# A change to a kernel

A Trainium2 kernel in raw Bass. Each change is traced through the code before it is run; then its result is given, and at the end why.

## The inputs

From the reference program:

~~~python
D_MODEL = 1024
BATCH = 1
SEQ = 256
DEPTH = 2
N_META = 16
HEAD_DIM = 64
A_Q_HEADS = D_MODEL // HEAD_DIM
A_KV_HEADS = A_Q_HEADS // 4
IDX_HEADS = 8
IDX_DIM = 64
B_HEADS = D_MODEL // HEAD_DIM
D_FF = 4 * D_MODEL
BLOCK = 128
TOPK_MAX = 256
ROPE_THETA = 10000.0
EPS = 1e-6
N_A = DEPTH // 2
N_B = DEPTH - N_A
A_Q_W = A_Q_HEADS * HEAD_DIM
A_KV_W = A_KV_HEADS * HEAD_DIM
IDX_Q_W = IDX_HEADS * IDX_DIM
A_SPLITS = (A_Q_W, A_Q_W + A_KV_W, A_Q_W + 2 * A_KV_W,
            A_Q_W + 2 * A_KV_W + IDX_Q_W, A_Q_W + 2 * A_KV_W + IDX_Q_W + IDX_DIM)
A_IN_W = A_SPLITS[-1] + IDX_HEADS
B_W = B_HEADS * HEAD_DIM
KV_IN_W = 2 * B_W + B_HEADS
N_MIXERS = 2
N_CONV_LAYERS = (DEPTH + N_MIXERS - 1) // N_MIXERS
N_ATTN_LAYERS = DEPTH // N_MIXERS
CONV_WIDTH = 3
ATT_HEADS = 8
ATT_HEAD_DIM = D_MODEL // (2 * ATT_HEADS)
Q_BLOCK = 128
PEER_HEADS = 8
PEER_KEYS = 128
PEER_N_EXPERTS = PEER_KEYS * PEER_KEYS
PEER_TOPK = 16
PEER_QK_DIM = 256
PEER_HALF = PEER_QK_DIM // 2
def setup_inputs(seed=0):
    out = dict(first_inputs(seed))
    for name, value in second_inputs(seed + 1).items():
        if name != "x":
            out[name + "_2"] = value
    return out
def setup_inputs(seed=0):
    import zlib
    import numpy as np
    out = dict(_drawn_inputs(seed))
    spreads = {}
    factors = {'a_q_gain': 8.0,
     'a_k_gain': 8.0,
     'kv_norm': 6.09,
     'kv_k_gain': 8.0,
     'b_q_gain': 8.0,
     'attn_subln_g_2': 23.29}
    for name, (base, spread) in spreads.items():
        noise = np.random.default_rng([zlib.crc32(name.encode()), seed]).standard_normal(out[name].shape)
        drawn = base * np.exp(spread * noise) if base else spread * noise
        out[name] = __import__('jax').numpy.asarray(drawn.astype(out[name].dtype))
    for name, factor in factors.items():
        out[name] = (out[name] * factor).astype(out[name].dtype)
    return out
~~~

## The kernel

This version passes the check below. Parts that the changes do not touch are left out, as marked.

~~~python
import math
from contextlib import ExitStack
import numpy as np
import concourse.bass as bass
from concourse import mybir
F32 = mybir.dt.float32
F32R = mybir.dt.float32r
U32 = mybir.dt.uint32
ALU = mybir.AluOpType
ACT = mybir.ActivationFunctionType
AX = mybir.AxisListType
P = 128
D = 1024
KC = D // P
SEQ = 256
N_META = 16
T = SEQ + N_META
FF = 4 * D
HD = 64
# ... lines 20 to 48 left out
ROWS = [(0, N_META), (N_META, P), (N_META + P, P)]
# ... lines 50 to 64 left out
    at = 0
# ... lines 66 to 74 left out
    at = 0
# ... lines 76 to 81 left out
def build(nc, xT_in, w_stream, wf_in, ada_w, tab_in, vec_in, alibi_in, subkeys, experts, lam_in, subln_in, out):
    ctx = ExitStack()
    with ctx:
        def sb(name, shape, dt=F32):
            return ctx.enter_context(nc.sbuf_tensor(name, shape, dt))
        def sem(name):
            return ctx.enter_context(nc.semaphore(name))
        def twin(name, shape, at):
            return nc.alloc_sbuf_tensor_at(name, shape, F32R, offset=at)
        at = -(-nc.sbuf_base // 32) * 32
# ... lines 92 to 104 left out
        at = -(-nc.sbuf_base // 32) * 32
        hT = sb("hT", [P, KC, T])
        hTl = twin("hTl", [P, KC, T], at)
        hfT = aside("hfT", [P, KC, P], at)
        xnt = aside("xnt", [P, KC, P], at + 4 * D)
        at = -(-nc.sbuf_base // 32) * 32
        hTh = sb("hTh", [P, KC, T], F32R)
# ... lines 112 to 121 left out
        negsel_r = sb("negsel_r", [P, 16], F32R)
# ... lines 123 to 127 left out
        banks = [ctx.enter_context(nc.psum_tensor(f"bank{i}", [P, TILE_N], F32)) for i in range(8)]
        def carve(start):
            at = [start]
            def take(*shape, dt=F32):
                n = int(np.prod(shape))
# ... lines 133 to 135 left out
                if dt is U32:
# ... lines 137 to 144 left out
        def arena_twin(name, shape, start):
            return twin(name, shape, arena_at + 4 * start)
# ... lines 147 to 153 left out
        h1l = arena_twin("h1l", [P, 32, T], m.at[0])
        h1T = m(32, T)
        h1h = arena_twin("h1h", [P, 32, T], m.at[0])
# ... lines 157 to 161 left out
        vA = m(3, 256)
# ... lines 163 to 179 left out
        kvl = arena_twin("kvl", [P, KC, T], m.at[0])
        kvT = m(KC, T)
        m = carve(ATT)
        smB, pB = m(2, 4, T), m(3, 4, T)
# ... lines 184 to 192 stand in the diff
        kvh = arena_twin("kvh", [P, KC, T], m.at[0])
        m(KC, T)
        att_sm, att_p = [smA, smB], [pA, pB]
        m = carve(max(after_a, m.at[0]))
# ... lines 197 to 237 left out
        zcl = arena_twin("zcl", [P, KC, SEQ], m.at[0])
        zcT = m(KC, SEQ)
        zch = arena_twin("zch", [P, KC, SEQ], 4 * KC * SEQ)
# ... lines 241 to 255 left out
        lam4 = m(4, HD)
        lprod = m(2, HD)
# ... lines 258 to 269 left out
        ident, ones = table("ident"), table("ones")
# ... lines 271 to 280 left out
        hn_hi, hn_split, kv_hi, kv_split = sem("hn_hi"), sem("hn_split"), sem("kv_hi"), sem("kv_split")
        ot_split, h1_hi, h1_split = sem("ot_split"), sem("h1_hi"), sem("h1_split")
        mod_hi, mod_split, zc_hi, zc_split = sem("mod_hi"), sem("mod_split"), sem("zc_hi"), sem("zc_split")
        lin_done = sem("lin_done")
# ... lines 285 to 291 stand in the diff
        s_done, sm_done, nmx_done, exp_done = sem("s_done"), sem("sm_done"), sem("nmx_done"), sem("exp_done")
        p_scaled, pt_done, pt_copied, pt_copied2, pv_done = (
            sem("p_scaled"), sem("pt_done"), sem("pt_copied"), sem("pt_copied2"), sem("pv_done"))
        ot_done, ot_copied = sem("ot_done"), sem("ot_copied")
# ... lines 296 to 299 left out
        fz_done, fln_done, c_ready = sem("fz_done"), sem("fln_done"), sem("c_ready")
# ... lines 301 to 332 left out
            return before(layer, n, lambda r: r + 1)
        def copies(layer, n):
            return before(layer, n, lambda r: min(r + 1, 2))
        def copies2(layer, n):
# ... lines 337 to 342 stand in the diff
        LAM_AT = 3 * PK
        Q_BANK = (0, 2, 6, 0)
        block = ctx.enter_context(nc.Block())
        @block.sync
# ... lines 347 to 362 left out
        def _(pool):
# ... lines 364 to 368 left out
            def split_lo(g, c):
                pool.wait_ge(hi_done, CPT * g + c + 1)
                nc.gpsimd.tensor_tensor(wlo[:, g % 2, c], wring[:, g % 2, c], whi[:, c].bitcast(F32), ALU.subtract).then_inc(lo_done, 1)
# ... lines 372 to 392 left out
        def _(pe):
            mm = nc.tensor.matmul
            def parts(hi, lo, n0, n1):
                return lambda kc: (hi[:, kc, n0:n1], lo[:, kc, n0:n1])
            def wparts(g, kc, c0, c1):
                if c1 - c0 <= P:
                    c, cols = c0 // P, slice(c0 % P, c0 % P + c1 - c0)
                    return whi[:, c, kc, cols], wlo[:, g % 2, c, kc, cols]
                cs = slice(c0 // P, c1 // P)
                return whi[:, cs, kc], wlo[:, g % 2, cs, kc]
            def mm3(dst, a, b, start, stop):
                mm(dst, a[0], b[0], start=start, stop=False)
                mm(dst, a[0], b[1], start=False, stop=False)
                return mm(dst, a[1], b[0], start=False, stop=stop)
# ... lines 407 to 421 left out
            def norm_sums(i, n0):
                for kc in range(KC):
                    pe.wait_ge(sq_ready, 8 * i + kc + 1)
                    last = mm(banks[4][:, 0:T - n0], ones[:, 0:P], sqT[:, kc, n0:T], start=kc == 0, stop=kc == KC - 1)
                last.then_inc(ss_ready, 1)
            def attention(layer):
                N = N_QUADS[layer]
                def scores(n):
                    r, x = quads[layer][n]
                    q0, nq = ROWS[r]
                    w = q0 + nq
                    at = quad_no(layer, n)
                    if layer == 0:
                        for half in range(2):
                            for b in range(4):
                                if n and half == 0:
                                    pe.wait_ge(sm_done, 4 * (at - 1) + b + 1)
                                g = slice(32 * b, 32 * b + 32)
                                last = mm(banks[b][0:nq, 0:w], qA[g, 2 * x + half, q0:w], kA[g, half, 0:w], start=half == 0,
                                          stop=half == 1)
                                if half:
                                    last.then_inc(s_done, 1)
                    else:
                        for b in range(4):
                            if n:
                                pe.wait_ge(sm_done, 4 * (at - 1) + b + 1)
                            g = slice(64 * (b % 2), 64 * (b % 2) + 64)
                            mm(banks[b][0:nq, 0:w], qB[g, 2 * x + b // 2, q0 - N_META:w - N_META], kB[g, 2 * x + b // 2, 0:w],
# ... lines 450 to 466 stand in the diff
                            pe.wait_ge(pt_copied2, copies2(layer, n))
                        for b in range(4):
                            last = nc.tensor.transpose(banks[4 + kt][0:nk, b * P:b * P + nq],
                                                       att_p[layer][0:nq, n % 3, b, k0:k0 + nk], ident[0:nq, 0:nq])
# ... lines 471 to 474 left out
                        pe.wait_ge(pt_copied2, copies2(layer, n + 1))
                def values_a(r):
                    nq = ROWS[r][1]
# ... lines 478 to 503 stand in the diff
                        scores(n)
                    if 2 <= n < N + 2:
                        turn(n - 2)
# ... lines 507 to 518 left out
            def ada_reduce(b):
# ... lines 520 to 522 left out
                for n in range(24):
                    last = mm(banks[5][:, n:n + 1], ada_acc[:, b % 2, n // 8, n % 8 * P:(n % 8 + 1) * P],
                              ones[:, 0:1], start=True, stop=True)
                last.then_inc(ada_red, 1)
            def mlp(layer, n0):
                n = T - n0
                g0 = G_W1[layer]
                rhs = parts(hTh, hTl, n0, T)
# ... lines 531 to 566 left out
            h_all = parts(hTh, hTl, 0, T)
            chunk(G_KI, 0, banks[0][:, 0:T], h_all, after(hn_split, 0))
            chunk(G_KI, 1, banks[1][:, 0:T], h_all)
            for r in (1, 2):
                q0, nq = ROWS[r]
                rows(G_KI, 2 * P, IDX_HEADS, banks[2][:, 8 * (r - 1):8 * r], parts(hTh, hTl, q0, q0 + nq), 1)
            pe.wait_ge(ki_roped, 1)
            chunk(G_QI, 0, banks[0][:, 0:T], h_all)
            chunk(G_QI, 1, banks[1][:, 0:T], h_all)
            pe.wait_ge(wi_ready, 1)
            chunk(G_QI, 2, banks[2][:, 0:T], h_all)
            chunk(G_QI, 3, banks[3][:, 0:T], h_all)
            pe.wait_ge(qi_roped, 1)
            chunk(G_KV, 0, banks[0][:, 0:T], h_all)
            chunk(G_KV, 1, banks[1][:, 0:T], h_all)
            pe.wait_ge(qi_roped, 2)
            for r, (q0, nq) in enumerate(ROWS):
                dst = banks[2][0:nq, 0:256] if r == 0 else banks[3][:, 256 * (r - 1):256 * r]
                rows(G_KV, 2 * P, 256, dst, parts(hTh, hTl, q0, q0 + nq), 0 if r == 0 else 1)
            def pair_sums(n):
# ... lines 587 to 589 left out
                mm(banks[4 + n % 2][:, 0:T], table("block32"), sq_pair[:, n % 2, 0], start=True, stop=False)
                mm(banks[4 + n % 2][:, 0:T], table("block32"), sq_pair[:, n % 2, 1], start=False,
# ... lines 592 to 594 left out
            for n in range(2 * IDX_HEADS):
                r, h = 1 + n // IDX_HEADS, n % IDX_HEADS
                q0, nq = ROWS[r]
# ... lines 598 to 603 left out
                mm(bank, qiA[g, 2 * (h // 4) + 1, q0:w], kiA[g, 1, 0:w], start=False, stop=True).then_inc(logit_done, 1)
            pe.wait_ge(logit_relu, 2 * IDX_HEADS)
            for n in range(4):
# ... lines 607 to 609 left out
                elif n == 1:
                    pe.wait_ge(v_ready, 3)
# ... lines 612 to 620 left out
            pe.wait_ge(ot_split, 6)
# ... lines 622 to 664 left out
            for n in range(12):
                x, half, r = n // 6, n // 3 % 2, n % 3
                q0, nq = ROWS[r]
# ... lines 668 to 682 left out
            pe.wait_ge(v_ready, 7)
            pe.wait_ge(c_ready, 1)
            pe.wait_ge(ident_ready, 2)
            attention(1)
            pe.wait_ge(ot_split, 14)
# ... lines 688 to 748 left out
            def mixer_parts(t):
# ... lines 750 to 765 left out
                for h in range(A_HEADS + 3):
                    if h < A_HEADS:
                        for p in range(2):
# ... lines 769 to 772 left out
                            mm(banks[4 + p][:, 0:w], dq[g, h], dk[g, h, 0:w], start=True, stop=True).then_inc(d_s, 1)
# ... lines 774 to 851 left out
            pq_in = parts(hTh, hTl, 0, SEQ)
            early = 0
            for h in range(PEER_HEADS + 1):
# ... lines 855 to 860 left out
                if h:
# ... lines 862 to 867 left out
                    for t in range(2):
                        for x in range(2):
                            last = mm(banks[4 + y % 2][:, (2 * t + x) * P:(2 * t + x + 1) * P],
# ... lines 871 to 895 left out
        def _(act):
            af = nc.scalar.activation
            seq = [0]
            def link(ins):
                seq[0] += 1
                ins.then_inc(act_seq, 1)
                act.wait_ge(act_seq, seq[0])
            def split_hi(g, c, free=0, p=0):
# ... lines 904 to 906 left out
                nc.scalar.copy(whi[:, c], wring[:, g % 2, c]).then_inc(hi_done, 1)
# ... lines 908 to 910 left out
            def hi_parts(dst, src, n0, n1, ready, done, at):
                for kc in range(KC):
                    act.wait_ge(ready, at + kc + 1)
                    nc.scalar.copy(dst[:, kc, n0:n1], src[:, kc, n0:n1]).then_inc(done, 1)
# ... lines 915 to 929 left out
            def attention(layer):
                N = N_QUADS[layer]
                def out_hi(n):
                    r, x = quads[layer][n]
                    q0, nq = ROWS[r]
                    if layer == 0:
                        units = [(2 * r + u, slice(4 * u, 4 * u + 4)) for u in range(2)] if x == 3 else []
                    else:
# ... lines 938 to 945 stand in the diff
                        q0, nq = ROWS[r]
                        w = q0 + nq
                        act.wait_ge(nmx_done, quad_no(layer, n) + 1)
                        if n >= 3:
                            act.wait_ge(pt_done, turns(layer, n - 2))
                        for b in range(4):
                            af(att_p[layer][0:nq, n % 3, b, 0:w], att_sm[layer][0:nq, n % 2, b, 0:w], ACT.Exp,
                               scale=HD ** -0.5 if layer == 0 else 1.0, bias=att_nmx[0:nq, n % 2, b:b + 1],
                               accum_out=att_sum[0:nq, n % 2, b:b + 1]).then_inc(exp_done, 1)
                    if 2 <= n < N + 2:
                        r, x = quads[layer][n - 2]
                        nq = ROWS[r][1]
# ... lines 958 to 964 stand in the diff
                                   ptA[r].rearrange("p k (g j) q -> p k g j q", g=4)[0:nk, kt, :, x, 0:nq])
                            nc.scalar.copy(dst, src).then_inc(pt_copied, 1)
                    if n >= 3:
                        out_hi(n - 3)
            def relus(layer, n):
                g0 = G_W1[layer]
                def hidden_hi(p, m):
                    act.wait_ge(h1_done, p * (2 * CPT) + (32 * layer + m + 1))
                    at = bass.ds(p * (2 * CPT) + m, 1)
                    nc.scalar.copy(h1h[:, at, 0:n], h1T[:, at, 0:n]).then_inc(h1_hi, 1)
# ... lines 975 to 994 left out
            nc.scalar.copy(ident_r[:, :], ident).then_inc(ident_ready, 1)
            nc.scalar.copy(negsel_r[:, :], table("negsel")).then_inc(ident_ready, 1)
            split_his(0)
            norm_root(0, 0)
            hi_parts(hTh, hT, 0, T, hn_ready, hn_hi, 0)
# ... lines 1000 to 1003 left out
            nc.scalar.mul(wiA, banks[2][:, 0:16], IDX_HEADS ** -0.5 * HD ** -0.5).then_inc(wi_ready, 1)
# ... lines 1005 to 1008 left out
            nc.scalar.copy(wfh[:, :, :], wf[:, :, :]).then_inc(wf_hi, 1)
            def pair_squares(n, g, c, b):
# ... lines 1011 to 1013 left out
                link(af(sq_pair[:, n % 2, 0], banks[b][:, 0:T], ACT.Square))
# ... lines 1015 to 1021 left out
                   bias=vcol("eps", eps)).then_inc(pair_rt, 1)
            pair_squares(0, G_KV, 0, 0)
            split_hi(3, 0)
            split_hi(3, 1)
# ... lines 1026 to 1031 stand in the diff
            pair_root(0, T, 1.0 / HD, 0)
            for n in range(2 * IDX_HEADS):
                w = sum(ROWS[1 + n // IDX_HEADS])
                act.wait_ge(logit_done, n + 1)
# ... lines 1036 to 1038 left out
            for n in range(1, 5):
                g, c = G_Q + (n - 1) // 2, 2 * ((n - 1) % 2)
                if n >= 2:
                    pair_root(n - 1, T, 1.0 / HD, 0)
# ... lines 1043 to 1045 left out
            pair_root(4, T, 1.0 / HD, 0)
# ... lines 1047 to 1050 left out
            hi_parts(hTh, hT, 0, T, hn_ready, hn_hi, 8)
# ... lines 1052 to 1055 left out
            hi_parts(hTh, hT, 0, T, hn_ready, hn_hi, 24)
# ... lines 1057 to 1072 left out
            link(af(fz[0:16, 1], banks[6][0:16, 0:T], ACT.Abs, bias=vcol("f_bias")[0:16]))
            af(fz[0:16, 0], banks[6][0:16, 0:T], ACT.Identity, bias=vcol("f_bias")[0:16]).then_inc(fz_done, 1)
            link(af(fz[0:16, 2], fz[0:16, 1], ACT.Exp, scale=-1.0))
            af(fz[0:16, 2], fz[0:16, 2], ACT.Ln, bias=ones[0:16, 0:1]).then_inc(fln_done, 1)
            for n in range(8, 16):
                head_chunk(n, G_BQ, qB, "gain_bq")
# ... lines 1079 to 1084 stand in the diff
                for r, (q0, nq) in enumerate(ROWS):
                    act.wait_ge(lin_done, CPT * (G_BV + x) + (3, 4, 4)[r])
                    if r == 1:
                        split_hi(G_BV + x + 1, 2, CPT)
                        split_hi(G_BV + x + 1, 3, CPT)
                    nc.scalar.copy(vB[0:nq, r, x * TILE_N:(x + 1) * TILE_N], banks[3 * x + r][0:nq, :]).then_inc(v_ready, 1)
# ... lines 1091 to 1094 left out
            hi_parts(hTh, hT, N_META, T, hn_ready, hn_hi, 32)
# ... lines 1096 to 1106 left out
            def gelu(s):
                r = s % RING
                act.wait_ge(dot_done, s + 1)
                link(af(gel8[:, r:r + 1], act8[:, r:r + 1], ACT.Gelu))
# ... lines 1111 to 1113 left out
                link(af(coef8[:, r:r + 1], gel8[:, r:r + 1], ACT.Copy, scale=gate[:, s // SLOTS % 2, at:at + 1]))
# ... lines 1115 to 1119 left out
            def copy_rows(b, q):
                if q:
                    act.wait_ge(ft_done, 2 * q)
                nc.scalar.copy(frow[:, b * TILE_N:(b + 1) * TILE_N], banks[frow_bank[q] + b][:, :]).then_inc(f_copied, 1)
# ... lines 1124 to 1128 left out
            def norm_parts(q):
                i, t = norm_of[q]
                tile = slice(t * P, (t + 1) * P)
# ... lines 1132 to 1144 left out
            def copy_row(g, n, dst):
                act.wait_ge(lin_done, CPT * (g + 1))
                nc.scalar.copy(dst, banks[6 + n % 2][:, :]).then_inc(row_copied, 1)
            def copy_turned(k, x, dst):
                act.wait_ge(row_turned, k + 1)
                nc.scalar.copy(dst, banks[4 + x % 2][:, :].rearrange("p (c n) -> p c n", c=CPT)).then_inc(turn_copied, 1)
            def mixer_parts(t):
                g0 = G_QKV + BESIDE * t
                tile = slice(t * P, (t + 1) * P)
# ... lines 1154 to 1168 left out
                for h in range(A_HEADS + 3):
# ... lines 1170 to 1177 left out
                    if 2 <= h < A_HEADS + 2:
# ... lines 1179 to 1182 left out
                        nc.scalar.copy(d_at[n % 2][:, 0:w], banks[6 + n % 2][:, 0:w]).then_inc(d_ptc, 1)
                    yield
                act.wait_ge(d_pvd, A_HEADS * (t + 1))
                for b in range(2):
                    nc.scalar.copy(d_o[:, b * TILE_N:(b + 1) * TILE_N], banks[2 * t + b][:, :]).then_inc(d_oc, 1)
# ... lines 1188 to 1194 left out
                for b in range(2):
                    act.wait_ge(o_turned, 2 * t + b + 1)
                    nc.scalar.copy(oT[:, 4 * b:4 * b + 4], banks[4 + b][:, :].rearrange("p (c n) -> p c n", c=CPT)).then_inc(
# ... lines 1198 to 1207 left out
                for b in range(2):
                    act.wait_ge(hrow_done, 4 + 2 * t + b + 1)
                    nc.scalar.copy(hrow[:, t, b * TILE_N:(b + 1) * TILE_N], banks[2 * t + b][:, :]).then_inc(hrow_copied, 1)
                yield
                def scores(x):
                    act.wait_ge(sk2_done, 4 * t + x + 1)
                    src = banks[2 * t + x % 2][:, :].rearrange("p (h s n) -> p h s n", h=2, s=2)
                    nc.scalar.copy(sc[:, 2 * x:2 * x + 2, t], src).then_inc(sc_copied, 2)
# ... lines 1216 to 1236 left out
            for c in range(16):
                act.wait_ge(lin_done, CPT * G_CONV + c + 1)
                dst = gbT[:, c] if c < 8 else gcT[:, c - 8]
                nc.scalar.copy(dst, banks[c % CPT][:, 0:SEQ]).then_inc(conv_copied, 1)
                split_hi(G_CONV + c // CPT + 1, c % CPT)
            split_his(G_CONV + 5)
            for kc in range(KC):
# ... lines 1244 to 1246 left out
                nc.scalar.copy(zch[:, kc], zcT[:, kc]).then_inc(zc_hi, 1)
# ... lines 1248 to 1256 left out
            for h in range(PEER_HEADS + 1):
                if h < PEER_HEADS:
                    if h >= 2:
                        act.wait_ge(sk_done, h - 1)
                    for x in range(2):
                        c = 2 * h + x
                        act.wait_ge(lin_done, CPT * G_PQ + c + 1)
                        nc.scalar.copy(pqT[:, h % 2, x], banks[(2, 3, 6, 7)[c % 4]][:, 0:SEQ]).then_inc(pq_copied, 1)
                        if c < 12:
                            split_hi(G_PQ + c // CPT + 1, c % CPT)
                if h:
                    y = h - 1
                    act.wait_ge(sk_done, y + 1)
                    nc.scalar.copy(sc[:, y], banks[4 + y % 2][:, :].rearrange("p (t s n) -> p t s n", t=2, s=2)).then_inc(
                        sc_copied, 1)
                if 1 <= h < 3:
                    t = h - 1
                    for b in range(2):
                        act.wait_ge(hrow_done, 2 * t + b + 1)
                        nc.scalar.copy(hrow[:, t, b * TILE_N:(b + 1) * TILE_N], banks[b][:, :]).then_inc(hrow_copied, 1)
# ... lines 1277 to 1297 left out
        def _(dve):
            v = nc.vector
            seq = [0]
            def link(ins):
                seq[0] += 1
                ins.then_inc(dve_seq, 1)
                dve.wait_ge(dve_seq, seq[0])
# ... lines 1305 to 1309 left out
            def split_lo(g, c, p=0):
                dve.wait_ge(hi_done, p * (2 * CPT) + (CPT * g + c + 1))
                v.tensor_tensor(wlo[:, g % 2, c], wring[:, g % 2, c], whi[:, c].bitcast(F32), ALU.subtract).then_inc(lo_done, 1)
# ... lines 1313 to 1315 left out
            def lo_part(dst, src, hi, hi_sem, n, done):
                dve.wait_ge(hi_sem, n)
                v.tensor_tensor(dst, src, hi.bitcast(F32), ALU.subtract).then_inc(done, 1)
            def norm_scale(i, n0, outs):
# ... lines 1320 to 1322 left out
                for dst, hi, lo, name, off, hi_sem, split_sem, at in outs:
                    for c in range(KC + 2):
# ... lines 1325 to 1327 left out
                        if c >= 2:
                            lo_part(lo[:, c - 2, n0:T], dst[:, c - 2, n0:T], hi[:, c - 2, n0:T], hi_sem, at + c - 1, split_sem)
            def turned_lo(n, q0, nq, b):
                src = banks[6 + b][:, :].rearrange("p (c q) -> p c q", c=4)[:, :, 0:nq]
                piece = slice(4 * b, 4 * b + 4)
                lo_part(hTl[:, piece, q0:q0 + nq], src, hTh[:, piece, q0:q0 + nq], ot_copied, n + 1, ot_split)
            def rope(a, b, out_a, out_b, done):
# ... lines 1335 to 1340 left out
                mark(v.tensor_tensor(out_a, rope_t[:, 0], rope_t[:, 1], ALU.subtract))
# ... lines 1342 to 1371 left out
            def select_round(r):
                w = sum(ROWS[r])
                s = scoreA[:, r - 1, 0:w]
                link(v.max(top8, s))
                link(v.match_replace(s, top8, s, GONE))
            def keys_selected(r):
                w = sum(ROWS[r])
                s = scoreA[:, r - 1, 0:w]
                link(v.tensor_scalar(maskA[:, r - 1, 0:w], s, GONE / 2, NEG, ALU.is_gt, ALU.mult))
                link(v.tensor_tensor(maskA[:, r - 1, 0:w], maskA[:, r - 1, 0:w], causal[:, T - w:T], ALU.add))
            def attention(layer):
                N = N_QUADS[layer]
                parts = ((0, 0, 0, 0, 1, 1, 1, 2, 2, 2, 2, 0, 0, 0, 0), (2, 2, 2, 2, 2, 2, 2, 2, 2, 0, 0))[layer]
                def masked(n):
                    r, x = quads[layer][n]
                    q0, nq = ROWS[r]
                    w = q0 + nq
# ... lines 1389 to 1395 left out
                    for b in range(4):
                        dve.wait_ge(s_done, 4 * at + b + 1)
# ... lines 1398 to 1400 left out
                    v.tensor_scalar(att_nmx[0:nq, n % 2], att_mx[0:nq, n % 2],
                                    -(HD ** -0.5) if layer == 0 else -1.0, None, ALU.mult).then_inc(nmx_done, 1)
                def turned(n):
                    r, x = quads[layer][n]
                    nq = ROWS[r][1]
# ... lines 1406 to 1410 left out
                    src = banks[6][:, :].rearrange("p (b q) -> p b q", b=4)
                    dst = ptB[:, n % 2, 2] if layer else ptA[2].rearrange("p k (g j) q -> p k g j q", g=4)[:, 2, :, x]
                    v.tensor_copy(dst, src).then_inc(pt_copied2, 1)
                def scaled(n):
                    r, x = quads[layer][n]
                    q0, nq = ROWS[r]
                    w = q0 + nq
                    dve.wait_ge(exp_done, 4 * quad_no(layer, n) + 4)
                    link(v.reciprocal(att_rs[0:nq, n % 2], att_sum[0:nq, n % 2]))
# ... lines 1420 to 1422 left out
                def out_lo(n):
                    r, x = quads[layer][n]
                    q0, nq = ROWS[r]
                    if layer == 0:
                        units = [(2 * r + u, slice(4 * u, 4 * u + 4)) for u in range(2)] if x == 3 else []
# ... lines 1428 to 1435 stand in the diff
                    if 1 <= n < N + 1:
                        scaled(n - 1)
                    if 2 <= n < N + 2:
                        turned(n - 2)
# ... lines 1440 to 1448 left out
            def squares(layer, n):
# ... lines 1450 to 1452 left out
                def hidden_lo(p, m):
                    at = bass.ds(p * (2 * CPT) + m, 1)
                    flat = lambda a: a[:, at, 0:n].rearrange("p a n -> p (a n)")
                    lo_part(flat(h1l), hidden(p, m), flat(h1h), h1_hi, p * (2 * CPT) + (32 * layer + m + 1), h1_split)
# ... lines 1457 to 1467 left out
                    two(p, 0, True)
                    two(p, 1, True)
                hidden_lo(0, 30)
                hidden_lo(0, 31)
# ... lines 1472 to 1477 stand in the diff
            split_los(1)
            for j in range(2):
                dve.wait_ge(lin_done, CPT * G_QI + 2 * j + 2)
                if j == 0:
                    dve.wait_ge(ki_roped, 1)
                else:
                    dve.wait_ge(qi_roped, 1)
                rope(banks[2 * j][:, 0:T], banks[2 * j + 1][:, 0:T], qiA[:, 2 * j], qiA[:, 2 * j + 1], qi_roped)
                split_lo(2, 2 * j)
                split_lo(2, 2 * j + 1)
            def ada_add(b):
                dve.wait_ge(ada_red, b + 1)
                link(v.tensor_tensor(adaM[:, b], banks[5][:, 0:24], vcol("ada_b", 24 * b, 24), ALU.add))
                v.tensor_scalar(adaM[:, b, 8:24], adaM[:, b, 8:24], 1.0, None, ALU.add).then_inc(ada_ready, 1)
            def pair_norm(n, b, gain, out_a, out_b):
                dve.wait_ge(pair_rt, n + 1)
                link(v.reciprocal(rinv[:, 1], rt[:, n % 2]))
                mark(v.scalar_tensor_tensor(pairn[:, 0], banks[b][:, 0:T], vcol(gain, 0), rinv[:, 1], ALU.mult, ALU.mult))
                link(v.scalar_tensor_tensor(pairn[:, 1], banks[b + 1][:, 0:T], vcol(gain, 1), rinv[:, 1], ALU.mult, ALU.mult))
                rope(pairn[:, 0], pairn[:, 1], out_a, out_b, pair_done)
                dve.wait_ge(pair_done, n + 1)
            dve.wait_ge(qi_roped, 2)
            split_los(3)
            pair_norm(0, 0, "gain_k", kA[:, 0], kA[:, 1])
            dve.wait_ge(wi_ready, 1)
            for n in range(2 * IDX_HEADS):
                r, h = 1 + n // IDX_HEADS, n % IDX_HEADS
                w = sum(ROWS[r])
# ... lines 1506 to 1525 left out
            norm_scale(1, 0, [(hT, hTh, hTl, "mlp_norm", 0, hn_hi, hn_split, 8)])
            squares(0, T)
            residual(G_W2[0], 0, 4, (3, 3, 3, 3, 3, 3, 3, 0))
            norm_scale(2, 0, [(kvT, kvh, kvl, "kv_norm", 0, kv_hi, kv_split, 0), (hT, hTh, hTl, "attn_norm", 8, hn_hi, hn_split, 16)])
            ada_add(0)
            lo_part(wfl[:, :, :], wf[:, :, :], wfh[:, :, :], wf_hi, 1, wf_split)
# ... lines 1532 to 1539 left out
                v.tensor_tensor(dst, dst, banks[6 + n % 2][:, 0:w], ALU.mult).then_inc(head_done, 1)
            def decay_sums():
                dve.wait_ge(fz_done, 1)
                link(v.tensor_scalar(fz[0:16, 3], fz[0:16, 0], 0.0, None, ALU.min))
# ... lines 1544 to 1551 stand in the diff
                    ada_part()
            for x in range(8):
                split_lo(G_BQ + x // CPT + 1, x % CPT)
                if x == 0:
# ... lines 1556 to 1580 left out
            norm_scale(3, N_META, [(hT, hTh, hTl, "mlp_norm", 8, hn_hi, hn_split, 24)])
# ... lines 1582 to 1588 left out
            def modulate_lo(i, dst, c):
                lo_part(hTl[:, c, 0:SEQ], dst[:, c, 0:SEQ], hTh[:, c, 0:SEQ], mod_hi, 8 * i + c + 1, mod_split)
            def layer_norm(i, dst=None):
                dve.wait_ge(xn_ready, 8)
                dve.wait_ge(mean_done, 1)
                for c in range(KC):
                    v.tensor_tensor(xnT[:, c], xnT[:, c], banks[4][:, 0:SEQ], ALU.subtract).then_inc(xc_done, 1)
                dve.wait_ge(rt2_done, 1)
                link(v.reciprocal(rinv[:, 0, 0:SEQ], rt[:, 0, 0:SEQ]))
                dve.wait_ge(xc_done, 8)
                scaled = []
                for n in range(KC + 4):
# ... lines 1601 to 1608 left out
                    if 2 <= n < KC + 2:
                        dve.wait_ge(ln_done, n - 1)
                        if dst is not None:
                            modulate_chunk(i + 1, dst, n - 2)
                    if n >= 4 and dst is not None:
                        modulate_lo(i + 1, dst, n - 4)
            def mixer_residual(i, g0):
                link(v.tensor_scalar(xaT, x2, ALPHA, None, ALU.mult))
# ... lines 1617 to 1621 left out
            def top16(rows, pump):
                for src, vals, inds in rows:
                    mark(v.max(vals[:, 0:8], src))
                pump()
                settle()
                for src, vals, inds in rows:
                    v.max_index(inds[:, 0:8], vals[:, 0:8], src)
                for src, vals, inds in rows:
                    mark(v.match_replace(src, vals[:, 0:8], src, GONE))
                pump()
                settle()
                for src, vals, inds in rows:
                    mark(v.max(vals[:, 8:16], src))
                pump()
                settle()
                for src, vals, inds in rows:
                    mark(v.max_index(inds[:, 8:16], vals[:, 8:16], src))
            def select_head(n, pump):
# ... lines 1640 to 1643 left out
                mark(v.tensor_tensor(cand.rearrange("p (i j) -> p i j", i=PK), sv[:, 0].unsqueeze(2).to_broadcast(square),
# ... lines 1645 to 1675 left out
            def norm_parts(q):
# ... lines 1677 to 1689 left out
                v.tensor_tensor(xnt[:, :, :], xnt[:, :, :], banks[6][:, 0:P].unsqueeze(1).to_broadcast([P, KC, P]), ALU.subtract).then_inc(xc2_done, 1)
# ... lines 1691 to 1695 left out
                v.tensor_tensor(xnt[:, :, :], xnt[:, :, :], rinv[:, 0, 0:P].unsqueeze(1).to_broadcast([P, KC, P]), ALU.mult).then_inc(xs_done, 1)
# ... lines 1697 to 1703 left out
            def mixer_parts(t):
# ... lines 1705 to 1709 left out
                for h in range(A_HEADS + 3):
                    n = A_HEADS * t + h
                    if h < A_HEADS:
                        for p in range(2):
# ... lines 1714 to 1717 left out
                            v.tensor_tensor_reduce(d_sm[:, k % 4, 0:w], banks[4 + p][:, 0:w], alibi[:, h, SEQ - w:SEQ],
                                                   HD ** -0.5, -3.0e38, ALU.add, ALU.max, d_mx[:, k:k + 1]).then_inc(d_smd, 1)
# ... lines 1720 to 1797 left out
            link(v.memset(zT[:, :, 0:2], 0.0))
# ... lines 1799 to 1802 left out
            for n in range(KC + 6):
# ... lines 1804 to 1807 left out
                for tap in range(3):
# ... lines 1809 to 1811 left out
                    src, w = zT[:, c, tap:tap + SEQ], vcol("conv_w", 8 * tap + c)
                    if tap == 0:
                        dve.wait_ge(conv_z, c + 1)
                        mark(v.tensor_scalar(zcT[:, c], src, w, None, ALU.mult))
                    else:
                        dve.wait_ge(dve_seq, tap_done[c])
                        mark(v.scalar_tensor_tensor(zcT[:, c], src, w, zcT[:, c], ALU.mult, ALU.add))
# ... lines 1819 to 1824 left out
                if 0 <= c < KC:
                    lo_part(zcl[:, c], zcT[:, c], zch[:, c], zc_hi, c + 1, zc_split)
# ... lines 1827 to 1846 left out
def _chunked(a):
    a = np.asarray(a).reshape(-1, KC, P)
# ... lines 1849 to 1853 left out
def _constants():
    tab = np.zeros((P, N_TAB), np.float32)
    def put(name, a):
        at, n = TAB[name]
        tab[:a.shape[0], at:at + n] = a
    part = np.arange(P)
    put("ident", np.eye(P, dtype=np.float32))
    put("ones", np.ones((P, T), np.float32))
    put("ones_mean", np.full((P, P), 1.0 / D, np.float32))
    put("block32", (part[:, None] // 32 == part[None, :] // 32).astype(np.float32))
    put("halves", (part[:, None] // 64 + 14 == np.arange(30)[None, :]).astype(np.float32))
    inv = np.float32(1.0) / (np.float32(10000.0) ** (np.arange(0, HD, 2, dtype=np.float32) / np.float32(HD)))
    ang = np.arange(T, dtype=np.float32)[None, :] * inv.astype(np.float32)[part % 32][:, None]
    put("cos", np.cos(ang))
    put("sin", np.sin(ang))
# ... lines 1869 to 1875 stand in the diff
    return tab, alibi
def kernel(**inputs):
    import concourse.bacc as bacc
    from concourse.bass_utils import run_bass_kernel_spmd
    i = {k: np.asarray(a) for k, a in inputs.items()}
    f32 = np.float32
    a_in = i["a_w_in"][0]
    wq, wk, wv, wqi, wki, wwi = np.split(a_in, [1024, 1280, 1536, 2048, 2112], axis=1)
    def halves(w, heads):
        w = w.reshape(D, -1, 2, HD // 2)[:, heads]
        return [w[:, :, s].reshape(D, -1) for s in (0, 1)]
    def pad(*parts):
        w = np.concatenate(parts, axis=1)
        return np.concatenate([w, np.zeros((D, TILE_N - w.shape[1]), f32)], axis=1) if w.shape[1] < TILE_N else w
# ... lines 1890 to 1901 left out
    w_stream = np.concatenate([_tiles(w) for w in mats])
    assert w_stream.shape[0] == N_TILES
    ada_w = i["ada_w_2"].reshape(4, KC, P, 3, D).transpose(0, 1, 3, 2, 4).reshape(96, P, D)
    vec = np.zeros((P, N_VEC), f32)
    def put(name, a):
        at, n = VEC[name]
        vec[:a.shape[0], at:at + n] = a
    for name in ("attn_norm", "mlp_norm", "kv_norm"):
        put(name, _chunked(i[name]))
    put("ln_g", _chunked(i["ln_g_2"]))
    put("ln_b", _chunked(i["ln_b_2"]))
    put("ada_b", _chunked(i["ada_b_2"]))
    for name, src in (("gain_q", "a_q_gain"), ("gain_k", "a_k_gain")):
        put(name, np.tile(i[src][0].reshape(2, 32).T, (4, 1)))
    put("gain_bk", np.tile(i["kv_k_gain"], 2)[:, None])
    put("gain_bq", np.tile(i["b_q_gain"][0], 2)[:, None])
    put("conv_w", _chunked(i["conv_w_2"][0]))
    put("c", _chunked(i["c_2"]))
    put("f_bias", i["kv_f_bias"][:, None])
    vec[:, VEC["eps"][0]:VEC["eps"][0] + 3] = [EPS, HD * EPS, LN_EPS]
    tab, alibi = _constants()
    tokens = np.concatenate([i["meta_tokens"], i["x"][0]], axis=0)
    arrays = {
# ... lines 1925 to 1932 left out
        "experts0": np.concatenate([i["peer_u_2"][0], i["peer_v_2"][0]], axis=1),
        "experts1": np.concatenate([i["peer_u_2"][1], i["peer_v_2"][1]], axis=1),
        "lam_in": np.tile(i["attn_lambda_2"][0][None], (P, 1, 1)),
        "subln_in": np.tile(i["attn_subln_g_2"][0][None], (P, 1)),
    }
    arrays = {k: np.ascontiguousarray(a, dtype=f32) for k, a in arrays.items()}
# ... lines 1939 to 1944 left out
    return np.ascontiguousarray(got.transpose(2, 1, 0).reshape(1, SEQ, D))
~~~

## The check

Each version is built for the chip and then run in the instruction-level simulator with its race detector on. The run must end, and the outputs must be finite and agree with the reference within bounds. A version can fail by a data race, a semaphore race, a deadlock, NaN or inf, wrong values, a read of memory that it has not written, or a refusal by the build. The simulator fills memory that was never written with NaN and refuses most reads of bytes that still belong to an earlier tile. The race detector takes semaphore waits and drains, with what follows from them, as order. Queue order serves between TensorE's matmuls and transposes, except in the row-tile case below; on another engine it does not order a compute instruction's write after an earlier compute instruction's read, whatever the distance. It also counts as data races, when nothing orders them, two engines on one PSUM bank and 32-partition quadrant, reads included; two matmuls from different row tiles of one tiling mode into one bank and quadrant; and two Pool instructions in which different Q7 cores both read or both write the same 16 partitions, the cores being counted from each operand's start partition. A wait on an engine's compute instruction covers its earlier compute instructions. Most reads of SBUF or PSUM bytes last written under another tensor's name are refused, padding included.

## Change 1, to the kernel above

~~~diff
--- before.py
+++ after.py
@@ -184,9 +184,7 @@
         kB = m(8, T)
         qB = m(8, SEQ)
         cT = m(T)
-        cth = arena_twin("cth", [P, T], m.at[0])
-        m(T)
-        ctl = arena_twin("ctl", [P, T], m.at[0])
+        c_parts = arena_twin("c_parts", [P, T], m.at[0])
         m(T)
         vB = m(3, D)
         ptB = m(2, 3, 4, P)
@@ -285,7 +283,8 @@
         sq_ready, ss_ready, rt_ready, hn_ready = sem("sq_ready"), sem("ss_ready"), sem("rt_ready"), sem("hn_ready")
         res_done = sem("res_done")
         dve_seq, act_seq, pool_seq = sem("dve_seq"), sem("act_seq"), sem("pool_seq")
-        ki_roped, wi_ready, qi_roped, v_ready = sem("ki_roped"), sem("wi_ready"), sem("qi_roped"), sem("v_ready")
+        ki_roped, wi_ready, qi_roped, v_ready, v_zero = (
+            sem("ki_roped"), sem("wi_ready"), sem("qi_roped"), sem("v_ready"), sem("v_zero"))
         pair_sq, pair_ss, pair_rt, pair_done = sem("pair_sq"), sem("pair_ss"), sem("pair_rt"), sem("pair_done")
         logit_done, logit_relu, logit_used = sem("logit_done"), sem("logit_relu"), sem("logit_used")
         ident_ready = sem("ident_ready")
@@ -337,6 +336,8 @@
             return before(layer, n, lambda r: int(r == 2))
         def outs(layer, n):
             return 2 * quads[0][n][0] + 1 if layer == 0 else 6 + n
+        def key_tile(r, kt):
+            return (0, P) if r and kt == 0 else ROWS[kt]
         norm_of = [(1, 0), (2, 0), (1, 1), (2, 1), (3, 0), (3, 1)]
         frow_bank = [0, 0, 2, 2, 0, 2]
         row_turns = {10 * t + n: 8 * t + k for t in range(2) for k, n in enumerate((1, 2, 3, 4, 7, 8, 9, 10))}
@@ -450,17 +451,15 @@
                                start=True, stop=False)
                         for b in range(4):
                             h = 4 * x + b
-                            for part in (cth, ctl):
-                                last = mm(banks[b][0:nq, 0:w], negsel_r[0:16, h:h + 1].to_broadcast([16, nq]), part[0:16, 0:w],
-                                          start=False, stop=part is ctl)
-                            last.then_inc(s_done, 1)
+                            mm(banks[b][0:nq, 0:w], negsel_r[:, h:h + 1].to_broadcast([P, nq]), c_parts[:, 0:w],
+                               start=False, stop=True).then_inc(s_done, 1)
                 def turn(n):
                     r, x = quads[layer][n]
                     q0, nq = ROWS[r]
                     at = quad_no(layer, n)
                     pe.wait_ge(p_scaled, 4 * at + 4)
                     for kt in range(r + 1):
-                        k0, nk = ROWS[kt]
+                        k0, nk = key_tile(r, kt)
                         if n and kt < 2:
                             pe.wait_ge(pt_copied, copies(layer, n - 1) + min(kt + 1, copies(layer, n) - copies(layer, n - 1)))
                         elif n and copies2(layer, n):
@@ -478,26 +477,23 @@
                     for u in range(2):
                         if r or u:
                             pe.wait_ge(ot_split, 2 * r + u)
-                        for g in (2 * u, 2 * u + 1):
-                            for par in range(2):
-                                dst = banks[7][64 * par:64 * par + 64, :].rearrange("p (u h q) -> p u h q", u=2, h=2)
+                        for par in range(2):
+                            dst = banks[7][64 * par:64 * par + 64, :].rearrange("p (u h q) -> p u h q", u=2, h=2)
+                            for g in (2 * u, 2 * u + 1):
                                 for kt in range(r + 1):
-                                    nk = ROWS[kt][1]
+                                    nk = key_tile(r, kt)[1]
                                     rhs = ptA[r].rearrange("p k (g h a) q -> p k g a h q", g=4, h=2)[0:nk, kt, g, par, :, 0:nq]
                                     last = mm(dst[:, g % 2, :, 0:nq], vA[0:nk, kt, g * HD:(g + 1) * HD], rhs, start=kt == 0,
                                               stop=kt == r)
                         last.then_inc(pv_done, 1)
                 def values_b(n):
                     r, x = quads[1][n]
-                    nq = ROWS[r][1]
                     pe.wait_ge(ot_split, outs(1, n))
-                    for b in range(4):
-                        h = 4 * x + b
+                    for pair in range(2):
+                        h = 4 * x + 2 * pair
                         for kt in range(r + 1):
-                            nk = ROWS[kt][1]
-                            at = (b // 2) * P
-                            last = mm(banks[7][64 * (b % 2):64 * (b % 2) + 64, at:at + nq], vB[0:nk, kt, h * HD:(h + 1) * HD],
-                                      ptB[0:nk, n % 2, kt, b, 0:nq], start=kt == 0, stop=kt == r)
+                            last = mm(banks[7][:, 2 * P * pair:2 * P * (pair + 1)], vB[:, kt, h * HD:(h + 2) * HD],
+                                      ptB[:, n % 2, kt, 2 * pair:2 * pair + 2], start=kt == 0, stop=kt == r)
                     last.then_inc(pv_done, 1)
                 for n in range(N + 3):
                     if n < N:
@@ -938,8 +934,15 @@
                         units = [(outs(1, n), slice(2 * x, 2 * x + 2))]
                     for unit, piece in units:
                         act.wait_ge(pv_done, unit + 1)
-                        src = banks[7][:, :].rearrange("p (c q) -> p c q", c=4)[:, 0:4 - 2 * layer, 0:nq]
-                        nc.scalar.copy(hTh[:, piece, q0:q0 + nq], src).then_inc(ot_copied, 1)
+                        if layer:
+                            src = banks[7][:, :].rearrange("p (c b q) -> p c b q", c=2, b=2)
+                            for b in range(2):
+                                half = slice(64 * b, 64 * b + 64)
+                                last = nc.scalar.copy(hTh[half, piece, q0:q0 + nq], src[half, :, b])
+                            last.then_inc(ot_copied, 1)
+                        else:
+                            src = banks[7][:, :].rearrange("p (c q) -> p c q", c=4)[:, :, 0:nq]
+                            nc.scalar.copy(hTh[:, piece, q0:q0 + nq], src).then_inc(ot_copied, 1)
                 for n in range(N + 3):
                     if n < N:
                         r, x = quads[layer][n]
@@ -958,7 +961,7 @@
                         if layer and n >= 4:
                             act.wait_ge(pv_done, outs(1, n - 4) + 1)
                         for kt in range(min(r + 1, 2)):
-                            nk = ROWS[kt][1]
+                            nk = key_tile(r, kt)[1]
                             act.wait_ge(pt_done, turns(layer, n - 2) + kt + 1)
                             src = banks[4 + kt][0:nk, :].rearrange("p (b q) -> p b q", b=4)[:, :, 0:nq]
                             dst = (ptB[0:nk, n % 2, kt, :, 0:nq] if layer else
@@ -1026,6 +1029,8 @@
             for r, (q0, nq) in enumerate(ROWS):
                 act.wait_ge(lin_done, CPT * G_KV + (3, 4, 4)[r])
                 src = banks[2][0:nq, 0:256] if r == 0 else banks[3][:, 256 * (r - 1):256 * r]
+                if r == 0:
+                    act.wait_ge(v_zero, 1)
                 nc.scalar.copy(vA[0:nq, r], src).then_inc(v_ready, 1)
             split_hi(3, 2, CPT)
             split_hi(3, 3, CPT)
@@ -1079,6 +1084,7 @@
                 if n == 8:
                     head_root(0, 1.0 / HD, 0)
             head_root(1, 1.0, 1)
+            act.wait_ge(v_zero, 2)
             for x in range(2):
                 split_hi(G_BV + x + 1, 0, 2)
                 split_hi(G_BV + x + 1, 1, 2)
@@ -1428,8 +1434,17 @@
                     else:
                         units = [(outs(1, n), slice(2 * x, 2 * x + 2))]
                     for unit, piece in units:
-                        src = banks[7][:, :].rearrange("p (c q) -> p c q", c=4)[:, 0:4 - 2 * layer, 0:nq]
-                        lo_part(hTl[:, piece, q0:q0 + nq], src, hTh[:, piece, q0:q0 + nq], ot_copied, unit + 1, ot_split)
+                        if layer:
+                            src = banks[7][:, :].rearrange("p (c b q) -> p c b q", c=2, b=2)
+                            dve.wait_ge(ot_copied, unit + 1)
+                            for b in range(2):
+                                half = slice(64 * b, 64 * b + 64)
+                                last = v.tensor_tensor(hTl[half, piece, q0:q0 + nq], src[half, :, b],
+                                                       hTh[half, piece, q0:q0 + nq].bitcast(F32), ALU.subtract)
+                            last.then_inc(ot_split, 1)
+                        else:
+                            src = banks[7][:, :].rearrange("p (c q) -> p c q", c=4)[:, :, 0:nq]
+                            lo_part(hTl[:, piece, q0:q0 + nq], src, hTh[:, piece, q0:q0 + nq], ot_copied, unit + 1, ot_split)
                 for n in range(N + 3):
                     if n < N:
                         masked(n)
@@ -1472,6 +1487,7 @@
             dve.wait_ge(x_landed, 16)
             dve.wait_ge(const_landed, 32)
             split_los(0)
+            v.memset(vA[:, 0], 0.0).then_inc(v_zero, 1)
             norm_scale(0, 0, [(hT, hTh, hTl, "attn_norm", 0, hn_hi, hn_split, 0)])
             dve.wait_ge(lin_done, CPT * G_KI + 2)
             rope(banks[0][:, 0:T], banks[1][:, 0:T], kiA[:, 0], kiA[:, 1], ki_roped)
@@ -1544,8 +1560,10 @@
                 dve.wait_ge(fln_done, 1)
                 link(v.tensor_tensor(fz[0:16, 3], fz[0:16, 3], fz[0:16, 2], ALU.subtract))
                 link(v.tensor_tensor_scan(cT[0:16], ones[0:16, 0:T], fz[0:16, 3], 0.0, ALU.mult, ALU.add))
-                link(v.tensor_copy(cth[0:16], cT[0:16]))
-                v.tensor_tensor(ctl[0:16], cT[0:16], cth[0:16].bitcast(F32), ALU.subtract).then_inc(c_ready, 1)
+                link(v.tensor_scalar(c_parts[:, :], ones, 0.0, None, ALU.mult))
+                link(v.tensor_copy(c_parts[0:16], cT[0:16]))
+                v.tensor_tensor(c_parts[32:48], cT[0:16], c_parts[0:16].bitcast(F32), ALU.subtract).then_inc(c_ready, 1)
+            v.memset(vB[:, 0], 0.0).then_inc(v_zero, 1)
             for x in range(8):
                 split_lo(G_BK + x // CPT + 1, x % CPT)
                 if x % 2:
@@ -1869,7 +1887,7 @@
     key, q = np.arange(T)[None, :], part[:, None] + N_META + P
     put("causal", np.where(key <= q, 0.0, NEG).astype(np.float32))
     put("iota16", np.tile(np.arange(PK, dtype=np.float32), (P, 1)))
-    put("negsel", -np.eye(16, dtype=np.float32))
+    put("negsel", np.concatenate([-np.eye(16), np.zeros((16, 16)), -np.eye(16)]).astype(np.float32))
     dist = (part[:, None] + P - np.arange(SEQ)[None, :]).astype(np.float32)
     slopes = 2.0 ** (-(8.0 / A_HEADS) * np.arange(1, A_HEADS + 1, dtype=np.float32))
     alibi = np.stack([np.where(dist >= 0, -s * dist * np.float32(HD ** 0.5), NEG) for s in slopes], 1).astype(np.float32)
~~~

### Trace

1. Hunks in order.
- Arena: `cth` and `ctl` become one F32R twin `c_parts` [128, 272]; `vB`, `ptB`, `kvh` move down 272 words.
- New semaphore `v_zero`.
- `key_tile`: (0, 128) for `r` > 0 and `kt` = 0, else `ROWS[kt]`.
- `scores`, layer 1: one matmul with K = 128 on `negsel_r[:, h]` and `c_parts`; `turn` uses `key_tile`.
- `values_a`: `par` outside `g`, `nk` from `key_tile`. `values_b`: two head pairs, output `banks[7]` 128 × 256 columns.
- ACT `out_hi`, layer 1: two half-partition copies.
- ACT `pt` copy: `nk` from `key_tile`.
- ACT waits `v_zero` 1 and 2.
- DVE `out_lo`, layer 1: two half-partition subtracts.
- DVE `memset(vA[:, 0])`.
- `decay_sums` fills `c_parts`; DVE `memset(vB[:, 0])`.
- Host table `negsel`: 48 rows.

2. Key tile arithmetic. `ROWS` = (0,16), (16,128), (144,128). For `r` = 1, `w` = 144: `kt` 0 transposes `att_p` columns 0:128, `kt` 1 columns 16:144, both inside the Exp's write `0:w`. For `r` = 2, `w` = 272: 0:128, 16:144, 144:272. Are keys 16..127 counted twice? Tile 0 meets `vA[0:128, 0]`, where rows 16:128 are the memset zeros and rows 0:16 come from `nc.scalar.copy(vA[0:nq, r], src)`. The extra rows add finite probabilities times zero. `ptA[r]` and `ptB` get 128 rows from the ACT copy with the same `nk`. For `r` = 0 `nk` stays 16. The values stay as before.

3. `values_a` order. With u = 0: par 0 runs g 0 then g 1, then par 1. Each (par, g) group finishes all `kt` before the next `start=True`, so a later start clears only the bits of a completed group; data stay. `pv_done` is still one increment per `u`, on the last matmul. Row tiles: for `r` = 0 all operands start at partition 0 with K = 16; for `r` > 0 all have K = 128. No second row tile writes bank 7 in `values_a`.

4. `values_b`. The operands drop `nk` and `nq`, which is sound only if layer 1 has no `r` = 0 quad. `qB[..., q0 - N_META:w - N_META]` with `qB` of 256 columns, and 11 entries of `parts` for N + 3, give N = 8: `r` = 1, 2, with `nq` = 128. For x = 0, pair 0: stationary `vB[:, kt, 0:128]` (heads 0, 1), moving `ptB[:, n % 2, kt, 0:2]`, 256 columns, output columns 0:256. Pair 1: heads 2, 3, columns 256:512. Last: x = 3, h = 14, `vB` columns 896:1024, in range. Pair 1's start comes after pair 0's stop. The useful blocks are partitions 0:64 with b = 0 and 64:128 with b = 1, which `src[half, :, b]` under `"p (c b q)"` selects, shape [64, 2, 128], matching `hTh[half, piece, q0:q0 + nq]`. All `kt` ≤ `r` slots of `ptB` are written on 128 rows.

5. Bank 7 readers, layer 1. ACT increments `ot_copied` once, on its second copy; a wait on it covers the first. DVE waits `ot_copied` ≥ unit + 1 before both subtracts, so the two engines do not overlap. PE waits `ot_split` ≥ 6 + n before rewriting; counts per unit are unchanged (n = 7 ends at 14, matching `pe.wait_ge(ot_split, 14)`). The subtract has one PSUM and one SBUF input, both starting at 0 or 64. Legal.

6. Decay matmul. `put` writes rows 0:48 of the zeroed `tab`; `nc.scalar.copy(negsel_r[:, :], table("negsel"))` covers 128 partitions, and PE waits `ident_ready` 2. The product gives −hi[h] − lo[h] from rows h and 32 + h. `c_parts[:, :]` is zeroed over [128, 272] from `ones` (272 columns), linked; the copy to `0:16` is linked; the subtract writes `32:48` and increments `c_ready`. Both SBUF inputs start at partition 0; only the output starts at 32, a quadrant start. The Trainium skill, "VectorE: DVE Perf Modes", states that the refusal concerns differing start partitions of the inputs, so it does not apply. Does a K = 128 matmul collide with the K = 64 score matmuls? Bank b receives one K = 64 matmul, then the K = 128 one, a different tiling mode. `s_done` still rises four times per quad.

7. `memset(vA[:, 0])`. It follows `split_los(0)`, whose waits on `hi_done` cover ACT instructions, and is the first use of those arena words in the printed lines. ACT waits `v_zero` ≥ 1 before writing `vA[0:16, 0]`; PE waits `v_ready` 3 later, so the zeros are ordered before `values_a`. Whether a start-up buffer shares those words is in the left-out lines between 147 and 163. `v_zero` has one incrementing engine and the two memsets are far apart behind linked waits, so value 1 belongs to the first.

8. `memset(vB[:, 0])`: what held those bytes, and is the last reader ordered? `m = carve(ATT)` restarts a carve for layer 1 after the one ending in `kvl`/`kvT`. Offsets from ATT in words: `smB` 2176, `pB` 3264, `kB` 2176, `qB` 2048, `cT` 272, `c_parts` 272, so `vB[:, 0]` is ATT + 10208 to ATT + 11232. The MLP carve holds `h1l`/`h1T` (8704 words) and `h1h` (8704 words); their starts and that of `kvT` are in lines left out, so the overlap cannot be formed exactly. The candidates are tested for order.
- `h1l`, `h1h`, read by PE in the W2 matmuls: `residual(G_W2[0], ...)` precedes on DVE and reads those results, and `norm_scale(2, ...)` depends on the residual. Covered.
- Layer 0 attention buffers: covered through `ot_copied`, `pv_done` and the linked DVE waits.
- `kvT`/`kvl`, read by PE for the BK and BV projections after this point: the old code already wrote `vB[0:nq, r, x*512...]` for x = 0 while the x = 1 projection still reads `kvl`, so `vB` could not overlap `kvl` at the old offset. The new start is 272 words lower, where `ctl` lay; `ctl` was written in `decay_sums`, called before BV's last reads of `kvl`. Those words therefore cannot be `kvl` either, as BV reads it afterwards.

9. DVE neighbours of that memset. Before it: `ada_add(0)` and `lo_part(wfl, ...)`, touching `adaM`, `wf`, `wfh`, `wfl`. The `ada_add` link covers all earlier DVE work, including the `kvT` reads of `norm_scale(2)`. The uncovered ones are the `adaM` scalar op and the `wfl` subtract; these buffers stay live while `vB` is used or during the forget matmul, and their placement is left out. After it, `split_lo` touches only `wlo`, `wring`, `whi`.

10. `act.wait_ge(v_zero, 2)` stands after `head_root(1, 1.0, 1)`; the memset precedes the BK loop on DVE and needs nothing from that ACT point, so no cycle forms. PE waits `v_ready` 7 before attention; that wait covers an ACT copy that follows the `v_zero` wait. The shift of `kvh` by 272 words moves it onto the old end of `ptB`, bytes of the same carve; ACT writes it in the norm before PE reads it, and space shrinks.

11. Weighing. No printed line yields a wrong value, an unwritten read or a changed count. The riskiest new access is the early `v.memset(vB[:, 0], 0.0)` over reused arena words; it is ordered after earlier users by the `link` in `ada_add(0)` and the residual waits, and before later users by `act.wait_ge(v_zero, 2)`. Second is the quadrant-moving subtract into `c_parts[32:48]`. The forecast is a pass.

Verdict before the run: it passes the check (chance of passing: 62 in 100).

### Result

The version passed the check. It also gave the right result on a Trainium2 chip.

## Why change 1 passed

A near version read memory that it had not written, or went out of bounds:

~~~text
RuntimeError: Attempt to read data for sbuf tensor c_parts_61 (id: 36) accessed memory that's potentially conflicting with
  - arena (line 86, 
~~~

From that version to this one:

~~~diff
--- before.py
+++ after.py
@@ -186,5 +186,5 @@
         cT = m(T)
         c_parts = arena_twin("c_parts", [P, T], m.at[0])
-        c_zero = m(T)
+        m(T)
         vB = m(3, D)
         ptB = m(2, 3, 4, P)
@@ -452,5 +452,5 @@
                         for b in range(4):
                             h = 4 * x + b
-                            mm(banks[b][0:nq, 0:w], negsel_r[0:64, h:h + 1].to_broadcast([64, nq]), c_parts[0:64, 0:w],
+                            mm(banks[b][0:nq, 0:w], negsel_r[:, h:h + 1].to_broadcast([P, nq]), c_parts[:, 0:w],
                                start=False, stop=True).then_inc(s_done, 1)
                 def turn(n):
@@ -1561,5 +1561,5 @@
                 link(v.tensor_tensor(fz[0:16, 3], fz[0:16, 3], fz[0:16, 2], ALU.subtract))
                 link(v.tensor_tensor_scan(cT[0:16], ones[0:16, 0:T], fz[0:16, 3], 0.0, ALU.mult, ALU.add))
-                link(v.memset(c_zero[0:64], 0.0))
+                link(v.tensor_scalar(c_parts[:, :], ones, 0.0, None, ALU.mult))
                 link(v.tensor_copy(c_parts[0:16], cT[0:16]))
                 v.tensor_tensor(c_parts[32:48], cT[0:16], c_parts[0:16].bitcast(F32), ALU.subtract).then_inc(c_ready, 1)
~~~

The easiest place to break was the new decay matmul, which reads `c_parts[:, 0:w]` on all 128 partitions while only `0:16` and `32:48` carry data. `c_parts` is an `arena_twin`, a second name over words of `arena`. The deciding rule is the check's: most reads of SBUF or PSUM bytes last written under another tensor's name are refused, padding included. `link(v.tensor_scalar(c_parts[:, :], ones, 0.0, None, ALU.mult))` writes all 128 partitions and 272 columns under the name `c_parts`, the two later writes overlay it, and `pe.wait_ge(c_ready, 1)` orders the matmul after them.

The near version zeroed the same words with `v.memset(c_zero[0:64], 0.0)`, where `c_zero = m(T)` is a view of `arena`. Partitions 16:32 and 48:64 were thus last written as `arena` and then read as `c_parts[0:64, 0:w]`. The message names this pair of tensors, `c_parts_61` and `arena`; it names no instruction, so the matmul as the reader is likely, being the only printed read of those partitions. The near version on a chip: not run.

The widened key tile holds because `memset(vA[:, 0])` and `memset(vB[:, 0])` zero rows 16:128, and the `v_zero` waits put them before ACT's copies into rows 0:16. The passing version was also right on the chip.

The trace in hindsight. Step 6 decided it: it found `c_parts[:, :]` zeroed over [128, 272] before the K = 128 read, though it did not say that the write must use the twin's name. Step 9's "After it, `split_lo` touches only `wlo`, `wring`, `whi`" is true of `split_lo` but incomplete as an account of the neighbours: the same loop also runs `ada_part()` under `if x % 2`, whose body is not printed. Step 8 states that `decay_sums` is called before BV's last reads of `kvl`, but the call is left out, so the call's place is an inference. Steps 7, 8, 9 and the `kvh` remark in step 10 rested on left-out arena layout; step 4 inferred N = 8 from the 11 entries of `parts`. The pass settles that both memsets are ordered against earlier users of their words, and that the subtract into `c_parts[32:48]` builds.

To carry over. When a matmul operand that is a twin over arena words is widened to partitions used only as padding, check that every partition and column it reads was last written under the twin's own name, not through the arena view.
